# A change to a kernel

A Trainium2 kernel in raw Bass. Each change is traced through the code before it is run; then its result is given, and at the end why.

## The inputs

From the reference program:

~~~python
D_MODEL = 1024
BATCH = 1
SEQ = 512
DEPTH = 2
N_EVEN = (DEPTH + 1) // 2
N_ODD = DEPTH // 2
MEM_LEN = 256
NORM_EPS = 1e-6
MLA_HEADS = 8
MLA_NOPE = 64
MLA_ROPE = 32
MLA_QK = MLA_NOPE + MLA_ROPE
MLA_V = 64
MLA_Q_RANK = 384
MLA_KV_RANK = 256
ROPE_BASE = 10000.0
Q_BLOCK = 128
RW_HEADS = 8
RW_HEAD = 64
RW_DIM = RW_HEADS * RW_HEAD
RW_DECAY_LORA = 64
RW_AAA_LORA = 64
RW_GATE_LORA = 128
RW_LN_EPS = 64e-5
MLA_IN = MLA_Q_RANK + MLA_KV_RANK + MLA_ROPE
RW_IN = 3 * RW_DIM + RW_DECAY_LORA + RW_AAA_LORA + RW_GATE_LORA
EVEN_IN = MLA_IN + RW_IN
EVEN_MIX = MLA_HEADS * MLA_V + RW_DIM
SSM_INNER = 2 * D_MODEL
SSM_HEAD = 64
SSM_HEADS = SSM_INNER // SSM_HEAD
SSM_GROUPS = 4
SSM_STATE = 128
SSM_CONV = 4
SSM_CHUNK = 256
SSM_CONV_DIM = SSM_INNER + 2 * SSM_GROUPS * SSM_STATE
ODD_IN = SSM_INNER + SSM_CONV_DIM + SSM_HEADS
X_HEADS = 4
X_HEAD = 128
X_DIM = X_HEADS * X_HEAD
FFN_HIDDEN = -((-8 * D_MODEL) // (3 * 256)) * 256
CHUNK = 64
HEAD_DIM = 64
H_SPARSE = 8
def setup_inputs(seed=0):
    out = dict(first_inputs(seed))
    for name, value in second_inputs(seed + 1).items():
        if name != "x":
            out[name + "_2"] = value
    return out
def setup_inputs(seed=0):
    import zlib
    import numpy as np
    out = dict(_drawn_inputs(seed))
    spreads = {}
    factors = {'mla_q_norm': 6.497,
     'mla_kv_norm': 4.877,
     'mla_q_hnorm': 6.539,
     'mla_k_hnorm': 7.034,
     'rw_a0': 2.773,
     'rw_ln_b': 4.328,
     'ssm_conv_b': 2.854,
     'xa_norm_x': 6.011,
     'xa_norm_mem': 4.43,
     'xa_q_hnorm': 6.008,
     'xa_k_hnorm': 6.376,
     'mod_b_2': 4.435,
     'norm1_g_2': 7.006,
     'norm2_g_2': 5.481,
     'forget_bias_2': 2.905,
     'conv_b_2': 8.0,
     'final_g_2': 2.729}
    for name, (base, spread) in spreads.items():
        noise = np.random.default_rng([zlib.crc32(name.encode()), seed]).standard_normal(out[name].shape)
        drawn = base * np.exp(spread * noise) if base else spread * noise
        out[name] = jnp.asarray(drawn.astype(out[name].dtype))
    for name, factor in factors.items():
        out[name] = (out[name] * factor).astype(out[name].dtype)
    return out
~~~

## The kernel

This version passes the check below. Parts that the changes do not touch are left out, as marked.

~~~python
from contextlib import ExitStack
import numpy as np
# ... lines 3 to 8 stand in the diff
AX = mybir.AxisListType.X
ds = bass.ds
P = 128
S = 512
ST = S // P
D = 1024
DT = D // P
EPS = 1e-6
NEG = -1e30
MEM = 256
MT = MEM // P
H_MLA, NOPE, ROPE, V_MLA = 8, 64, 32, 64
QK = NOPE + ROPE
Q_RANK, KV_RANK = 384, 256
RW = 512
RT = RW // P
CH = 64
# ... lines 26 to 29 left out
FFN = 2816
FT = FFN // P
HD = 64
N_TOK = 2768
# ... lines 34 to 49 stand in the diff
        return self.last_tiles if self.is_last(c) else self.tiles
    def cols(self, c):
        return self.last if self.is_last(c) else self.width
class Link:
    def __init__(self, eng, sem):
        self.eng, self.sem, self.base, self.n = eng, sem, 0, 0
# ... lines 56 to 58 left out
    def mark(self, ins):
        self.n += 1
        ins.then_inc(self.sem, 1)
    def wait(self):
        self.eng.wait_ge(self.sem, self.base + self.n)
    def begin(self, i, per):
        self.start, self.per, self.n0 = self.n, per, self.n
        self.base, self.n = i * per + self.start, 0
    def end(self, trips):
        assert self.n == self.per, f"{self.n} steps in a turn, {self.per} said"
        self.base, self.n = 0, self.start + trips * self.per
# ... lines 70 to 80 stand in the diff
        self.const_at = A_CONST
# ... lines 82 to 91 stand in the diff
            a = a.rearrange("p (a b c) -> p a b c", a=dims[0], b=dims[1])
        return a
    def const(self, *dims):
        off = self.const_at
        self.const_at += int(np.prod(dims))
        assert self.const_at <= A_WORK, self.const_at
        return self.view(off, *dims)
    def stage(self):
# ... lines 100 to 128 stand in the diff
                        self.load_chunk(sp, w, 2 * i + s, s)
# ... lines 130 to 136 stand in the diff
        if at < len(self.plan):
            for c in range(min(2, self.plan[at].n)):
# ... lines 139 to 145 stand in the diff
        self.k = k
    def __enter__(self):
        k = self.k
        self.free = list(k.pools[k.parity])
        self.ctx = ExitStack()
        self.block = self.ctx.enter_context(k.nc.Block())
        old = k.pools[1 - k.parity]
        @self.block.gpsimd
        def _(pool):
            pool.sem_clear(range(old[0].num, old[-1].num + 1))
# ... lines 156 to 159 left out
    def signals(self, n):
        out, self.free = self.free[:n], self.free[n:]
        return out if n > 1 else out[0]
def turns(eng, w, link=None, per=0):
# ... lines 164 to 176 left out
def project(k, w, matmuls, finish, links=0, before=None, before_links=0):
    nc, PS = k.nc, k.PS
    with k.stage() as st:
        bank_free, act_done, step = st.signals(3)
        k.bank_free = bank_free
        block = st.block
        @block.sync
        def _(sp):
            k.run_loads(sp, w)
        @block.tensor
        def _(pe):
            for c, s, i in turns(pe, w):
                k.wait_loaded(pe, w, c if isinstance(c, int) else (c, i), s)
                for j in range(w.tiles_of(c)):
                    pe.wait_ge(bank_free, c * w.tiles + j + 1)
                    matmuls(pe, c, j, (w.first + s) % 2, s * 4 + j).then_inc(k.tiles_done, 1)
        if before is not None:
            @block.scalar
            def _(act):
                for c, s, i in turns(act, w):
                    for j in range(w.tiles_of(c)):
                        act.wait_ge(k.tiles_done, c * w.tiles + (w.tile0 + j + 1))
                        before(act, c, j, s * 4 + j).then_inc(act_done, 1)
        @block.vector
        def _(dve):
            dve.sem_inc(bank_free, 2 * w.tiles)
            link = Link(dve, step)
            for c, s, i in turns(dve, w, link, 2 * w.tiles * links):
                for j in range(w.tiles_of(c)):
                    if before is not None:
                        dve.wait_ge(act_done, c * w.tiles + j + 1)
# ... lines 208 to 213 stand in the diff
        wt = k.ring(slot, KT, cols)
        m = min(P, cols - j * P)
        for t in range(KT):
# ... lines 217 to 219 left out
def tok_matmuls(k, w, KT, lhs):
    def run(pe, c, j, slot, bank):
        cols = w.cols(c)
# ... lines 223 to 228 left out
def columns(k, W, n_cols, width, last=0, tok=False, col0=0, tok_tiles=ST):
    KT = W.shape[0] // P
    wv = W.rearrange("(t p) n -> p t n", p=P)
# ... lines 232 to 234 left out
    w.width, w.last = width, last
    def load(sp, c, slot, sem):
        cols = w.cols(c)
# ... lines 238 to 252 stand in the diff
    link(dve.reciprocal(r, r))
    link(dve.scalar_tensor_tensor(out=t, in0=v, scalar=-0.5, in1=r, op0=ALU.mult, op1=ALU.mult))
    link(dve.tensor_tensor(t, t, r, ALU.mult))
    link(dve.scalar_tensor_tensor(out=r, in0=t, scalar=1.5, in1=r, op0=ALU.add, op1=ALU.mult))
def norm(k, src, T, group, dst, sq, n_sq, ones, dim, eps=EPS, width=S, gain=None, shift=None, r=None, eps_op=ALU.add):
    nc, PS = k.nc, k.PS
# ... lines 259 to 261 left out
    with k.stage() as st:
        squared, summed, mean_ready, root_ready, sq_free, step, rr, done = st.signals(8)
        block = st.block
# ... lines 265 to 267 left out
        def apply(dve, link, g):
            dve.wait_ge(root_ready, g + 1)
            inverse_root(dve, link, mean(g % 2), r(g % 2), r(2)[:, 0:width])
            for t in range(g * group, (g + 1) * group):
                if dst(t) is not src(t):
                    dve.wait_ge(sq_free, T if n_sq >= T else t + 1)
# ... lines 274 to 281 left out
                ins.then_inc(done, 1)
        @block.scalar
        def _(act):
            for t in range(T):
                if t >= n_sq:
                    act.wait_ge(sq_free, t - n_sq + 1)
                act.activation(sq(t % n_sq), src(t), ACT.Square).then_inc(squared, 1)
                if (t + 1) % group == 0 and t // group >= 1:
                    root(act, t // group - 1)
            root(act, G - 1)
        @block.tensor
        def _(pe):
            for t in range(T):
                g = t // group
                if t % group == 0 and g >= 2:
                    pe.wait_ge(mean_ready, g - 1)
                pe.wait_ge(squared, t + 1)
                pe.matmul(PS[:, g % 2, 0:width], ones, sq(t % n_sq), start=t % group == 0,
                          stop=t % group == group - 1).then_inc(sq_free, 1)
# ... lines 301 to 311 left out
def head_norm(k, src, H, dk, gain, tiles, tmp, r):
# ... lines 313 to 317 left out
    with k.stage() as st:
        mean_ready, root_ready, step = st.signals(3)
        block = st.block
# ... lines 321 to 331 left out
        def _(act):
            act.wait_ge(mean_ready, 1)
            act.activation(r, mean, ACT.Sqrt).then_inc(root_ready, 1)
def to_features(k, src, F, dst, tiles=ST):
    nc, PS = k.nc, k.PS
    with k.stage() as st:
        turned, taken = st.signals(2)
        block = st.block
        @block.tensor
        def _(pe):
            for f in range(F):
                if f >= 4:
                    pe.wait_ge(taken, f - 3)
                for t in range(tiles):
                    m = pe.transpose(PS[:, f % 4, t * P:(t + 1) * P], src[:, t, f * P:(f + 1) * P], k.ident)
                m.then_inc(turned, 1)
        @block.vector
        def _(dve):
            for f in range(F):
                dve.wait_ge(turned, f + 1)
                dve.tensor_copy(dst(f), PS[:, f % 4, 0:tiles * P]).then_inc(taken, 1)
def attention(k, heads, dk, load_q, load_k, v_of, dv, out_of, scale, work, key_tiles, mask=None):
    nc, PS = k.nc, k.PS
    KT = key_tiles(ST - 1)
    at = work
# ... lines 357 to 368 left out
    QB, KB, SB, TB, OB = 0, 1, (2, 3), (4, 5), (6, 7)
    with k.stage() as st:
        staged, turned, q_up, k_up, scored, peaked, expd, p_turned, p_up, mixed, out_done, step = st.signals(12)
        block = st.block
# ... lines 373 to 406 left out
        def _(act):
            with act.Fori(0, heads) as h:
                act.wait_ge(turned, h + 1)
                act.activation(qT[0:dk, :], PS[0:dk, QB, :], ACT.Copy, scale=scale).then_inc(q_up, 1)
                def exps(t):
# ... lines 412 to 415 left out
                    src = sm[t % 2][:, 0:n] if mask else PS[:, SB[t % 2], 0:n]
                    act.activation(prob[t % 2][:, 0:n], src, ACT.Exp, bias=top[:, t:t + 1],
                                   accum_out=total[:, t:t + 1]).then_inc(expd, 1)
                def up(t):
# ... lines 420 to 430 left out
        def _(dve):
            link = Link(dve, step)
            per = ST * 2
# ... lines 434 to 467 left out
def setup(k):
    nc, dram, PS = k.nc, k.dram, k.PS
# ... lines 470 to 477 left out
        k.cols[name] = sum(r[2] for r in rows)
# ... lines 479 to 494 left out
    k.par = k.const(n_rows)
    k.bc = {}
# ... lines 497 to 502 left out
        k.bc[name] = k.const(ap.shape[0])
    k.dcol = k.const(INNER // P)
    k.dt_bias, k.a_neg = k.const(1), k.const(1)
    k.pos = [k.const(ST), k.const(ST)]
    HALF = [ROPE // 2, 8]
# ... lines 508 to 513 stand in the diff
    at = A_WORK + n_tiles * P + (ST + MT) * D
    pos_i = [k.view(at + ST * i, ST) for i in range(2)]
    freq = [k.view(at + 8, ROPE // 2), k.view(at + 8 + ROPE // 2, 8)]
    ang, turn, red = (k.view(at + 64 + i * 128, ST * (ROPE // 2)) for i in range(3))
    ROWS, N_DMA = [], 0
    with k.stage() as st:
        rows_in, x_ready, small_in, shapes, base_ready, turned, taken, step, sin_ready, ang_ready, rows_zero = st.signals(11)
        block = st.block
        at_row = 0
        for name, ap, n in rows:
            done = 0
            while done < n:
                m = min(n - done, P - at_row % P)
                ROWS.append((at_row // P, at_row % P, m, ap[done:done + m, :]))
                at_row, done = at_row + m, done + m
        @block.sync
        def _(sp):
            sp.dma_start(x_in, dram["x"][0].rearrange("(t p) n -> p t n", p=P)).then_inc(x_ready, 16)
            sp.dma_start(mem_in, dram["mem"][0].rearrange("(t p) n -> p t n", p=P)).then_inc(x_ready, 16)
            k.load_first(sp, 0)
        @block.scalar
        def _(act):
# ... lines 536 to 538 left out
            for name, ap in bcast:
                act.dma_start(k.bc[name], ap.partition_broadcast(P)).then_inc(small_in, 16)
            for dst, name in ((k.dt_bias, "ssm_dt_bias"), (k.a_neg, "ssm_a_log")):
                act.dma_start(dst[0:SSM_H, :], dram[name][0].rearrange("(p a) -> p a", a=1)).then_inc(small_in, 16)
# ... lines 543 to 547 left out
            for n in range(2):
# ... lines 549 to 552 left out
                act.activation(k.cos[n].rearrange("p t h -> p (t h)"), turn[:, 0:m], ACT.Sin).then_inc(sin_ready, 1)
# ... lines 554 to 583 left out
            select(k.upper, ALU.is_ge, 0.0, 0, [[1, P]], -1)
            pool.wait_ge(base_ready, step_n)
            pool.tensor_copy(k.headones, k.blocks).then_inc(shapes, 1)
# ... lines 587 to 592 stand in the diff
                if n >= 4:
                    pe.wait_ge(taken, n - 3)
# ... lines 595 to 610 left out
        def _(dve):
# ... lines 612 to 618 left out
            for t in range(n_tiles):
# ... lines 620 to 622 left out
                dve.tensor_copy(k.par[:, t * P:t * P + m], PS[:, n % 4, 0:m]).then_inc(taken, 1)
# ... lines 624 to 657 left out
def col(k, name, t=0):
    c = k.cols[name]
    if isinstance(t, int):
        return k.par[:, c + t:c + t + 1]
    return k.par[:, ds(t + c, 1)]
def rms_mem(k):
    sq = k.view(A_WORK, 8, MEM)
    r = k.view(A_WORK + 8 * MEM, 5, MEM)
    norm(k, lambda t: k.memT[:, t, :], DT, DT, lambda t: k.memT[:, t, :], lambda t: sq[:, t, :], 8, k.ones, D,
         width=MEM, r=lambda g: r[:, g, :])
# ... lines 668 to 671 left out
def tile(a, n):
    return a[:, n:n + 1, :] if isinstance(n, int) else a[:, ds(n, 1), :]
def rope(k, v, n, first, half, cos, sin, tmp):
# ... lines 675 to 680 left out
    with k.stage() as st:
        step = st.signals(1)
# ... lines 683 to 692 left out
def seq(k, steps):
    with k.stage() as st:
        step = st.signals(1)
        @st.block.vector
        def _(dve):
            link = Link(dve, step)
            for f in steps:
                link(f(dve))
def add_to_x(k, KT, rhs, w, gate=None):
    def finish(dve, link, c, j, bank):
        x = tile(k.X, c * w.tiles + j)
        if gate is None:
            return dve.tensor_tensor(x, k.PS[:, bank:bank + 1, :], x, ALU.add)
# ... lines 706 to 711 stand in the diff
    def __call__(self, *dims):
        a = self.k.view(self.at, *dims)
        self.at += int(np.prod(dims))
        return a
def cross_attention(k, l, w):
# ... lines 717 to 728 left out
    attention(k, X_H, X_HD,
              lambda dve, h, dst: dve.tensor_copy(dst, q[:, :, ds(h * X_HD, X_HD)]),
              lambda dve, h, dst: dve.tensor_copy(dst, kv[:, :, ds(h * X_HD, X_HD)]),
              lambda h, c: kv[:, c, ds(h * X_HD + 512, X_HD)], X_HD,
# ... lines 733 to 751 stand in the diff
        d = dram
        plan = {}
        def add(name, W, n_cols, width, **kw):
            plan[name] = columns(k, W, n_cols, width, **kw)
# ... lines 756 to 778 stand in the diff
        k.plan_weights(list(plan.values()))
        setup(k)
        rms_mem(k)
        if "even" in parts:
            even(k, plan)
# ... lines 784 to 797 stand in the diff
        finish(k, out, last=stop is None)
def finish(k, out, last):
    nc, PS = k.nc, k.PS
    src = k.X
    if last:
        rms_x(k, lambda t: col(k, "final_g_2", t))
        src = k.H
    y = k.view(A_WORK, ST, D)
    with k.stage() as st:
# ... lines 807 to 819 left out
        def _(dve):
            for n in range(2 * ST):
                dve.wait_ge(turned, n + 1)
                dve.tensor_copy(y[:, n // 2, (n % 2) * 512:(n % 2 + 1) * 512], PS[:, n % 4, :]).then_inc(taken, 1)
        @st.block.sync
        def _(sp):
            for t in range(ST):
                sp.wait_ge(taken, 2 * t + 2)
                sp.dma_start(out[0, t * P:(t + 1) * P, :], y[:, t, :]).then_inc(stored, 16)
            sp.wait_ge(stored, 16 * ST)
# ... lines 830 to 855 left out
    for t0, T, name in ((0, 3, "mla_q_norm"), (3, 2, "mla_kv_norm")):
# ... lines 857 to 884 left out
def rwkv(k, p, y, at):
    nc, PS = k.nc, k.PS
# ... lines 887 to 891 left out
    w2, a2, g2 = take(RW), take(RW), take(RW)
# ... lines 893 to 898 left out
        loaded, shifted, bent, made, taken, step = st.signals(6)
        block = st.block
        @block.sync
        def _(sp):
            sp.dma_start(w2[0:64, :], k.dram["rw_w2"][0]).then_inc(loaded, 16)
            sp.dma_start(a2[64:128, :], k.dram["rw_a2"][0]).then_inc(loaded, 16)
            sp.dma_start(g2, k.dram["rw_g2"][0]).then_inc(loaded, 16)
        @block.vector
        def _(dve):
            link = Link(dve, step)
            link.mark(dve.tensor_tensor(diff[:, :, 1:S], p[:, :, 0:S - 1], p[:, :, 1:S], ALU.subtract))
            link(dve.tensor_scalar(diff[:, :, 0:1], p[:, :, 0:1], -1.0, None, ALU.mult))
            for t in [12, 13] + list(range(12)):
                dve.scalar_tensor_tensor(out=p[:, t, :], in0=diff[:, t, :], scalar=col(k, "rw_mu", t), in1=p[:, t, :],
                                         op0=ALU.mult, op1=ALU.add).then_inc(shifted, 1)
            dve.memset(reset, 1.0)
# ... lines 915 to 960 left out
        summed, taken, e_ready, e_used, step, c_ready = st.signals(6)
        @st.block.tensor
        def _(pe):
            for t in range(RT):
                pe.matmul(PS[:, t, :], k.headones, bonus[:, t, :], start=True, stop=True).then_inc(summed, 1)
        @st.block.scalar
        def _(act):
            act.activation(e, c, ACT.Exp).then_inc(e_ready, 1)
            act.wait_ge(e_used, 1)
            act.activation(e, c, ACT.Exp, scale=-1.0).then_inc(e_ready, 1)
            act.wait_ge(c_ready, 1)
            act.wait_ge(e_used, 2)
            act.activation(e, c, ACT.Exp).then_inc(e_ready, 1)
# ... lines 974 to 993 left out
        def _(pe):
            for t in range(RT):
                pe.matmul(PS[:, t, :], k.headones, y[:, t, :], start=True, stop=True).then_inc(summed, 1)
        @st.block.vector
        def _(dve):
            dve.wait_ge(summed, RT)
            for t in range(RT):
                dve.scalar_tensor_tensor(out=y[:, t, :], in0=PS[:, t, :], scalar=-1.0 / CH, in1=y[:, t, :],
                                         op0=ALU.mult, op1=ALU.add)
# ... lines 1003 to 1007 left out
def recurrence(k, ka, kb, kk, kr, kv, lam, y, at):
    nc, PS = k.nc, k.PS
    NP = RT
    take = Region(k, at)
    bd = {n: take(NP, P) for n in ("a", "b", "k", "r", "v")}
    A, AT = [take(NP, P) for _ in range(2)], [take(NP, P) for _ in range(2)]
    KT, BR, KR, TT = (take(NP, P) for _ in range(4))
    V, S0, W, U = (take(NP, CH) for _ in range(4))
    BTOK, KTOK, YBD = take(NP, P), take(NP, P), take(NP, P)
    assert take.at <= at + 9500, take.at - at
    src = {"a": ka, "b": kb, "k": kk, "r": kr, "v": kv}
# ... lines 1019 to 1031 left out
        made, shaped, copied, zeroed = st.signals(4)
# ... lines 1033 to 1126 left out
                shape("A", dve.tensor_tensor(A[0], bank(0), masked(k.below), ALU.mult))
# ... lines 1128 to 1132 left out
                shape("KT", dve.tensor_tensor(KT, bank(2), masked(k.above), ALU.mult))
# ... lines 1134 to 1162 left out
    W = d["od_w_in"][0]
# ... lines 1164 to 1168 left out
    nc, PS = k.nc, k.PS
# ... lines 1170 to 1181 left out
    def before(act, c, j, bank):
        n = c * 4 + j
        act.wait_ge(k.bank_free, c * 4 + j + 1)
        return act.activation(tile(taps, bank), PS[:, bank:bank + 1, :], ACT.Identity, bias=col(k, "ssm_conv_b", n),
                              scale=col(k, "ssm_conv_w3", n))
    def finish(dve, link, c, j, bank):
        n = c * 4 + j
        for lag in (1, 2):
# ... lines 1190 to 1193 left out
        link(dve.scalar_tensor_tensor(out=v, in0=PS[:, bank, 0:S - 3], scalar=col(k, "ssm_conv_w0", n), in1=v,
                                      op0=ALU.mult, op1=ALU.add))
        return dve.tensor_copy(tile(xbc, n), tile(taps, bank))
    project(k, w, fm_matmuls(k, w, DT, h), finish, links=3, before=before)
# ... lines 1198 to 1201 left out
        bent, used, dt_step, dt_act, step = st.signals(5)
# ... lines 1203 to 1266 left out
    sg = k.view(x_tok_at, 8, S)
# ... lines 1268 to 1274 left out
    project(k, w, fm_matmuls(k, w, DT, h), finish_z, links=1, before=before_z)
# ... lines 1276 to 1280 left out
def state_space(k, xbc, x_tok, cum, cum_tok, dt, at):
    nc, PS = k.nc, k.PS
    take = Region(k, at)
    WIDE = sum(S - t * P for t in range(ST))
    off = [sum(S - u * P for u in range(t)) for t in range(ST)]
# ... lines 1286 to 1292 left out
    with k.stage() as st:
        staged, made, cb_done, row_ready, spread, seg_ready, expd, m_ready, mixed, y_done, step, x_staged = st.signals(12)
        @st.block.tensor
        def _(pe):
            with pe.Fori(0, GROUPS) as g:
# ... lines 1298 to 1307 left out
                def mix(e):
                    pe.wait_ge(x_staged, g * (HG // 2) + (e // 2 + 1))
                    pe.wait_ge(m_ready, g * HG + (e + 1))
                    half, bank = e % 2, 4 + (e // 2) % 4
# ... lines 1312 to 1321 left out
        def _(act):
            with act.Fori(0, GROUPS) as g:
                for e in range(HG):
                    act.wait_ge(seg_ready, g * HG + (e + 1))
                    act.activation(dec[e % 2], dec[e % 2], ACT.Exp).then_inc(expd, 1)
        @st.block.vector
        def _(dve):
            link = Link(dve, step)
            with dve.Fori(0, GROUPS) as g:
# ... lines 1331 to 1336 left out
                for t in range(ST):
                    dve.wait_ge(made, g * ST + (t + 1))
# ... lines 1339 to 1342 left out
                def row(e):
                    dve.tensor_scalar(one_row[e % 2][0:SSM_H, :], cum[0:SSM_H, :],
                                      k.ident[0:SSM_H, ds(g * HG + e, 1)], None, ALU.mult).then_inc(row_ready, 1)
# ... lines 1346 to 1374 left out
                        if e // 2 + 1 < HG // 2:
                            stage_x(e // 2 + 1)
                out(HG // 2 - 1)
# ... lines 1378 to 1394 stand in the diff
        wt = k.ring(slot, DT, 512)
        for t in range(DT):
            ins = pe.matmul(PS[:, bank, 0:1], wt[:, t, j * P:(j + 1) * P], k.par[:, c0 + t:c0 + t + 1],
                            start=t == 0, stop=t == DT - 1)
        return ins
# ... lines 1400 to 1406 stand in the diff
                lambda dve: dve.tensor_tensor(gain, gain, k.par[:, n0:n0 + DT], ALU.mult)])
    rms_x(k, lambda t: k.gain1[:, t:t + 1], shift=lambda t: mod_col(0, t))
    take = Region(k)
    T = take(ST, N_TOK)
# ... lines 1411 to 1415 left out
    for first, heads in ((0, 8), (OFF_KA, 1), (OFF_QI, 8), (OFF_KI, 1)):
# ... lines 1417 to 1449 left out
    def gate(act, c, j, bank):
        act.wait_ge(k.bank_free, c * 4 + j + 1)
        return act.activation(bent[:, bank, :], PS[:, bank, :], ACT.Sigmoid)
# ... lines 1453 to 1462 left out
        link(dve.tensor_tensor(gb, gb, PS[:, bank:bank + 1, :], ALU.mult))
        return dve.tensor_tensor(ya, ya, gb, ALU.add)
# ... lines 1465 to 1499 stand in the diff
    DW = 80
    qs, qT, kT = take(ST, DW), take(S), take(S)
    rel = [take(S) for _ in range(2)]
    N = ST
    with k.stage() as st:
        staged, turned, q_up, scored, bent, added, k_turned, k_up, ready = st.signals(9)
# ... lines 1506 to 1523 left out
        def _(act):
            act.sem_inc(bent, ST)
            with act.Fori(0, 8) as h:
                act.wait_ge(turned, h + 1)
                act.activation(qT[0:HD, :], PS[0:HD, 0, :], ACT.Copy).then_inc(q_up, 1)
                for t in range(ST):
                    n = (t + 1) * P
                    act.wait_ge(scored, h * N + t + 1)
                    act.wait_ge(added, h * N + t + 1)
                    act.activation(rel[t % 2][:, 0:n], PS[:, 2 + t, 0:n], ACT.Relu, scale=HD ** -0.5).then_inc(bent, 1)
        @st.block.vector
        def _(dve):
            dve.sem_inc(added, 2)
# ... lines 1537 to 1550 left out
def top_keys(k, score, at):
    TAKEN = -3e38
    eight = k.view(at, ST, 8)
    with k.stage() as st:
        step, = (st.signals(1),)
# ... lines 1556 to 1574 left out
def forget_sums(k, T, cum, l, at):
    nc, PS = k.nc, k.PS
    a, b = k.view(at, ST, 8), k.view(at + 32, ST, 8)
    bias = k.bc[f"forget_bias{l}"].unsqueeze(1).to_broadcast([P, ST, 8])
    with k.stage() as st:
        step, ready, bent, summed = st.signals(4)
# ... lines 1581 to 1594 left out
        def _(act):
            act.wait_ge(ready, 1)
            act.activation(b, b, ACT.Exp).then_inc(bent, 1)
            act.wait_ge(ready, 2)
            act.activation(b, b, ACT.Ln).then_inc(bent, 1)
        @st.block.tensor
        def _(pe):
            pe.wait_ge(ready, 3)
            for t in range(ST):
                for u in range(t + 1):
                    m = pe.matmul(PS[:, 0, t * 8:(t + 1) * 8], k.upper if u == t else k.ones, a[:, u, :],
                                  start=u == 0, stop=u == t)
            m.then_inc(summed, 1)
# ... lines 1608 to 1611 left out
    arrays, dram = {}, {}
# ... lines 1613 to 1615 left out
        dram[name] = nc.dram_tensor(f"in_{name}", a.shape, mybir.dt.from_np(a.dtype), kind="ExternalInput").ap()
# ... lines 1617 to 1620 left out
~~~

## The check

Each version is built for the chip and then run in the instruction-level simulator with its race detector on. The run must end, and the outputs must be finite and agree with the reference within bounds. A version can fail by a data race, a semaphore race, a deadlock, NaN or inf, wrong values, a read of memory that it has not written, or a refusal by the build. The simulator fills memory that was never written with NaN and refuses most reads of bytes that still belong to an earlier tile.

## Change 1, to the kernel above

~~~diff
--- before.py
+++ after.py
@@ -3,6 +3,7 @@
 import concourse.bass as bass
 from concourse import mybir
 F32 = mybir.dt.float32
+F32R = mybir.dt.float32r
 I32 = mybir.dt.int32
 ALU = mybir.AluOpType
 ACT = mybir.ActivationFunctionType
@@ -34,16 +35,18 @@
 TOPK = 128
 OFF_KA, OFF_VA, OFF_QI, OFF_KI, OFF_WI, OFF_QF, OFF_KF, OFF_VF, OFF_FF = (
     512, 576, 640, 1152, 1216, 1224, 1736, 2248, 2760)
-SLOT = 5632
+SLOT = 4096
 A_X, A_H, A_RING = 0, 4096, 8192
 A_CONST = A_RING + 2 * SLOT
-A_WORK = A_CONST + 5700
+A_WORK = A_CONST + 5760
 A_END = 53150
+SPLIT = 26624
 class Weights:
     def __init__(self, chunks, full, tiles, last_tiles, load, dmas=1):
         self.n, self.full, self.tiles, self.load, self.dmas = chunks, full, tiles, load, dmas
         self.last_tiles = last_tiles
         self.pairs = full // 2
+        self.split = False
     def is_last(self, c):
         return isinstance(c, int) and c == self.n - 1 and self.full < self.n
     def tiles_of(self, c):
@@ -70,11 +73,16 @@
 class K:
     def __init__(self, nc, ctx, dram):
         self.nc, self.dram = nc, dram
-        self.A = ctx.enter_context(nc.sbuf_tensor("arena", [P, A_END], F32))
+        self.A = ctx.enter_context(nc.sbuf_tensor("kept", [P, A_WORK], F32))
+        base = nc.sbuf_base
+        self.W = ctx.enter_context(nc.sbuf_tensor("work", [P, A_END - A_WORK], F32))
+        self.R = nc.alloc_sbuf_tensor_at("work_split", [P, SPLIT], F32R, offset=base)
+        assert nc.sbuf_base == base + 4 * (A_END - A_WORK)
         self.PS = ctx.enter_context(nc.psum_tensor("banks", [P, 8, 512], F32))
         self.pools = [[nc.alloc_semaphore(f"stage{q}_signal{i}") for i in range(14)] for q in range(2)]
         self.weights_loaded = [nc.alloc_semaphore(f"weights_loaded{i}") for i in range(2)]
         self.tiles_done = nc.alloc_semaphore("tiles_done")
+        self.tiles_split = nc.alloc_semaphore("tiles_split")
         self.parity = 0
         self.X = self.view(A_X, 8, 512)
         self.H = self.view(A_H, 8, 512)
@@ -82,10 +90,15 @@
         self.cols = {}
         self.plan = []
         self.at = 0
-    def view(self, off, *dims):
+    def split_view(self, off, *dims):
+        return self.view(off, *dims, of=self.R)
+    def view(self, off, *dims, of=None):
         n = int(np.prod(dims))
-        assert off + n <= A_END, (off, dims)
-        a = self.A[:, off:off + n]
+        assert off + n <= (A_WORK if off < A_WORK else A_END), (off, dims)
+        if off >= A_WORK:
+            off -= A_WORK
+            of = of or self.W
+        a = (of or self.A)[:, off:off + n]
         if len(dims) == 2:
             a = a.rearrange("p (a b) -> p a b", a=dims[0])
         elif len(dims) == 3:
@@ -100,29 +113,39 @@
         return Stage(self)
     def plan_weights(self, plan):
         first, in_slot, ends = 0, [0, 0], []
-        tiles = 0
+        tiles, split = 1, 1
         for w in plan:
-            w.first, w.before, w.tile0 = first, list(in_slot), tiles
+            w.first, w.before, w.tile0, w.split0 = first, list(in_slot), tiles, split
             w.ends_before = list(ends)
             for c in range(w.n):
                 in_slot[(first + c) % 2] += 16 * w.dmas
                 tiles += w.tiles_of(c)
-                ends.append(tiles)
+                if w.split:
+                    split += w.tiles_of(c)
+                ends.append((self.tiles_split, split) if w.split else (self.tiles_done, tiles))
             first += w.n
         self.plan = plan
     def ring(self, slot, *dims):
         return self.view(A_RING + slot * SLOT, *dims)
     def load_chunk(self, sp, w, c, s):
         slot = (w.first + s) % 2
+        done, at = (self.tiles_split, w.split0) if w.split else (self.tiles_done, w.tile0)
         if isinstance(c, int):
-            ends = w.ends_before + [w.tile0 + w.tiles * (m + 1) for m in range(w.n)]
+            ends = w.ends_before + [(done, at + w.tiles * (m + 1)) for m in range(w.n)]
             if w.first + c >= 2:
-                sp.wait_ge(self.tiles_done, ends[w.first + c - 2])
+                sp.wait_ge(*ends[w.first + c - 2])
         else:
-            sp.wait_ge(self.tiles_done, w.tile0 + w.tiles * (c - 1))
+            sp.wait_ge(done, at + w.tiles * (c - 1))
         w.load(sp, c, slot, self.weights_loaded[slot])
-    def run_loads(self, sp, w):
-        if w.pairs > 1:
+    def run_loads(self, sp, w, rider=None):
+        if rider:
+            assert w.pairs * 2 + 1 >= w.n
+            rider.load(sp, 0)
+            rider.load(sp, 1)
+            for c in range(2, w.n):
+                self.load_chunk(sp, w, c, c % 2)
+                rider.load(sp, c)
+        elif w.pairs > 1:
             if w.pairs > 2:
                 with sp.Fori(1, w.pairs) as i:
                     for s in range(2):
@@ -130,7 +153,7 @@
             else:
                 for s in range(2):
                     self.load_chunk(sp, w, 2 + s, s)
-        for c in range(max(2 * w.pairs, 2), w.n):
+        for c in range(w.n if rider else max(2 * w.pairs, 2), w.n):
             self.load_chunk(sp, w, c, c % 2)
         self.load_first(sp, self.plan.index(w) + 1)
     def load_first(self, sp, at):
@@ -139,7 +162,11 @@
                 self.load_chunk(sp, self.plan[at], c, c % 2)
     def wait_loaded(self, eng, w, c, s):
         slot = (w.first + s) % 2
-        turn = c // 2 if isinstance(c, int) else c[1]
+        turn = c // 2 if isinstance(c, int) else c[1] if isinstance(c, tuple) else None
+        if turn is None:
+            assert w.dmas * 8
+            eng.wait_ge(self.weights_loaded[slot], c * (8 * w.dmas) + (w.before[slot] + 8 * w.dmas * (2 - s)))
+            return
         eng.wait_ge(self.weights_loaded[slot], w.before[slot] + 16 * w.dmas * (turn + 1))
 class Stage:
     def __init__(self, k):
@@ -208,6 +235,125 @@
                     else:
                         dve.wait_ge(k.tiles_done, c * w.tiles + (w.tile0 + j + 1))
                     finish(dve, link, c, j, s * 4 + j).then_inc(bank_free, 1)
+def walk(eng, w, link=None, per=0):
+    loop = min((w.n - 1) // 2, w.pairs)
+    if loop > 1:
+        with eng.Fori(0, loop) as i:
+            if link:
+                link.begin(i, per)
+            for s in range(2):
+                for j in range(w.tiles):
+                    yield (2 * i + s, s, j), ((2 * i + s, s, j + 1) if j + 1 < w.tiles else (2 * i + (s + 1), 1 - s, 0))
+            if link:
+                link.end(loop)
+    rest = [(c, c % 2, j) for c in range(2 * loop if loop > 1 else 0, w.n) for j in range(w.tiles_of(c))]
+    yield from zip(rest, rest[1:] + [None])
+class Rider:
+    def __init__(self, k, W, chunk0, slot_at, out, bias, x):
+        self.k, self.chunk0, self.out, self.bias, self.x = k, chunk0, out, bias, x
+        self.slot = k.view(slot_at, DT, 512)
+        self.W = W.rearrange("(t p) n -> p t n", p=P)
+    def signals(self, st):
+        self.loaded, self.made, self.added = st.signals(3)
+    def load(self, sp, c):
+        if c >= 1:
+            sp.wait_ge(self.made, c)
+        sp.dma_start(self.slot, self.W[:, :, ds((c + self.chunk0) * 512, 512)]).then_inc(self.loaded, 16)
+    def multiply(self, pe, c):
+        pe.wait_ge(self.loaded, 16 * c + 16)
+        pe.wait_ge(self.added, c + 1)
+        for j in range(4):
+            for t in range(DT):
+                m = pe.matmul(self.k.PS[:, 7, j:j + 1], self.slot[:, t, j * P:(j + 1) * P], self.x[:, t:t + 1],
+                              start=t == 0, stop=t == DT - 1)
+        m.then_inc(self.made, 1)
+    def add(self, dve, c):
+        dve.wait_ge(self.made, c + 1)
+        n = (c + self.chunk0) * 4
+        dve.tensor_tensor(self.out[:, ds(n, 4)], self.k.PS[:, 7, 0:4], self.bias[:, ds(n, 4)], ALU.add).then_inc(self.added, 1)
+def project_split(k, w, KT, hi, lo, wt_at, finish, links=0, before=None, rider=None):
+    nc, PS = k.nc, k.PS
+    assert w.split
+    halves = k.split_view(wt_at, 4, KT, P)
+    def bank_of(s, j):
+        return j if w.tiles == 4 else w.tiles * s + j
+    prime = w.tiles if w.tiles == 4 else 2 * w.tiles
+    def source(c, s, j):
+        return k.ring((w.first + s) % 2, KT, w.cols(c))[:, :, j * P:(j + 1) * P]
+    with k.stage() as st:
+        bank_free, act_done, step, rounded = st.signals(4)
+        k.bank_free = bank_free
+        if rider:
+            rider.signals(st)
+        block = st.block
+        assert w.tiles % 2 == 0
+        @block.sync
+        def _(sp):
+            k.run_loads(sp, w, rider)
+        @block.tensor
+        def _(pe):
+            for (c, s, j), _next in walk(pe, w):
+                n = c * w.tiles + j
+                pe.wait_ge(k.tiles_split, n + (w.split0 + 1))
+                pe.wait_ge(bank_free, n + 1)
+                if rider and j == 0:
+                    rider.multiply(pe, c)
+                whi, wlo = halves[:, 2 * (j % 2)], halves[:, 2 * (j % 2) + 1]
+                bank = PS[:, bank_of(s, j)]
+                for t in range(KT):
+                    pe.matmul(bank, whi[:, t], hi(t), start=t == 0, stop=False)
+                    pe.matmul(bank, whi[:, t], lo(t), start=False, stop=False)
+                    m = pe.matmul(bank, wlo[:, t], hi(t), start=False, stop=t == KT - 1)
+                m.then_inc(k.tiles_done, 1)
+        @block.scalar
+        def _(act):
+            def ahead(c, s, j):
+                k.wait_loaded(act, w, c, s)
+                n = c * w.tiles + j
+                if not isinstance(n, int) or n >= 2:
+                    act.wait_ge(k.tiles_done, n + (w.tile0 - 1))
+                act.activation(halves[:, 2 * (j % 2)], source(c, s, j), ACT.Copy).then_inc(rounded, 1)
+            ahead(0, 0, 0)
+            for (c, s, j), nxt in walk(act, w):
+                if nxt:
+                    ahead(*nxt)
+                if before is not None:
+                    act.wait_ge(k.tiles_done, c * w.tiles + (w.tile0 + j + 1))
+                    before(act, c, j, bank_of(s, j)).then_inc(act_done, 1)
+        @block.vector
+        def _(dve):
+            dve.sem_inc(bank_free, prime)
+            if rider:
+                dve.sem_inc(rider.added, 1)
+            link = Link(dve, step)
+            def ahead(c, s, j):
+                n = c * w.tiles + j
+                dve.wait_ge(rounded, n + 1)
+                dve.tensor_tensor(halves[:, 2 * (j % 2) + 1], source(c, s, j), halves[:, 2 * (j % 2)],
+                                  ALU.subtract).then_inc(k.tiles_split, 1)
+            ahead(0, 0, 0)
+            for (c, s, j), nxt in walk(dve, w, link, 2 * w.tiles * links):
+                if nxt:
+                    ahead(*nxt)
+                if before is not None:
+                    dve.wait_ge(act_done, c * w.tiles + j + 1)
+                else:
+                    dve.wait_ge(k.tiles_done, c * w.tiles + (w.tile0 + j + 1))
+                finish(dve, link, c, j, bank_of(s, j)).then_inc(bank_free, 1)
+                if rider and j == 0:
+                    rider.add(dve, c)
+def split(k, T, src, hi, lo):
+    with k.stage() as st:
+        rounded = st.signals(1)
+        @st.block.scalar
+        def _(act):
+            for t in range(T):
+                act.activation(hi(t), src(t), ACT.Copy).then_inc(rounded, 1)
+        @st.block.vector
+        def _(dve):
+            for t in range(T):
+                dve.wait_ge(rounded, t + 1)
+                dve.tensor_tensor(lo(t), src(t), hi(t), ALU.subtract)
 def fm_matmuls(k, w, KT, rhs):
     def run(pe, c, j, slot, bank):
         cols = w.cols(c)
@@ -238,15 +384,16 @@
         sp.dma_start(k.ring(slot, KT, cols), wv[:, :, ds(c * width + col0, cols)]).then_inc(sem, 16)
     w.load = load
     return w
-def column_pairs(k, W, half, width=256):
+def column_pairs(k, W, half, width=256, chunk0=0, chunks=None):
     KT = W.shape[0] // P
     wv = W.rearrange("(t p) n -> p t n", p=P)
     def load(sp, c, slot, sem):
         dst = k.ring(slot, KT, 2 * width)
         for i in range(2):
             sp.dma_start(dst[:, :, i * width:(i + 1) * width],
-                         wv[:, :, ds(c * width + i * half, width)]).then_inc(sem, 16)
-    w = Weights(half // width, half // width, 2 * width // P, 0, load, dmas=2)
+                         wv[:, :, ds(c * width + (i * half + chunk0 * width), width)]).then_inc(sem, 16)
+    n = chunks or half // width
+    w = Weights(n, n, 2 * width // P, 0, load, dmas=2)
     w.width, w.last = 2 * width, 0
     return w
 def inverse_root(dve, link, v, r, t):
@@ -508,6 +655,7 @@
     k.cos = [k.const(ST, h) for h in HALF]
     k.sin = [k.const(ST, h) for h in HALF]
     k.memT = k.const(DT, MEM)
+    k.mod, k.gain1, k.gain2 = [k.const(48) for _ in range(2)], k.const(DT), k.const(DT)
     staging = k.view(A_WORK, n_tiles, P)
     x_in = k.view(A_WORK + n_tiles * P, ST, D)
     mem_in = k.view(A_WORK + n_tiles * P + ST * D, MT, D)
@@ -587,6 +735,8 @@
         @block.tensor
         def _(pe):
             n = 0
+            pe.sem_inc(k.tiles_done, 1)
+            pe.sem_inc(k.tiles_split, 1)
             pe.wait_ge(shapes, 1)
             pe.wait_ge(x_ready, 32)
             for f in range(DT):
@@ -706,6 +856,14 @@
         return dve.scalar_tensor_tensor(out=x, in0=k.PS[:, bank:bank + 1, :], scalar=gate(c * w.tiles + j), in1=x,
                                         op0=ALU.mult, op1=ALU.add)
     project(k, w, fm_matmuls(k, w, KT, rhs), finish)
+def add_to_x_split(k, KT, hi, lo, w, wt_at, gate=None):
+    def finish(dve, link, c, j, bank):
+        x = tile(k.X, c * w.tiles + j)
+        if gate is None:
+            return dve.tensor_tensor(x, k.PS[:, bank:bank + 1, :], x, ALU.add)
+        return dve.scalar_tensor_tensor(out=x, in0=k.PS[:, bank:bank + 1, :], scalar=gate(c * w.tiles + j), in1=x,
+                                        op0=ALU.mult, op1=ALU.add)
+    project_split(k, w, KT, hi, lo, wt_at, finish)
 class Region:
     def __init__(self, k, at=A_WORK):
         self.k, self.at = k, at
@@ -733,19 +891,49 @@
               lambda h, t: o[:, t:t + 1, ds(h * X_HD, X_HD)], X_HD ** -0.5, take.at, lambda t: MT)
     to_features(k, o, 4, lambda f: oT[:, f, :])
     add_to_x(k, 4, lambda t: oT[:, t, :], w[2])
-def ffn(k, l, w):
+FFN_HALVES = ((0, 6), (6, 5))
+def add_ffn(k, plan, name, up, down):
+    for n, (c0, m) in enumerate(FFN_HALVES):
+        plan[f"{name}_up{n}"] = column_pairs(k, up, FFN, chunk0=c0, chunks=m)
+        plan[f"{name}_down{n}"] = columns(k, down[c0 * 256:(c0 + m) * 256, :], D, 256)
+        for which in ("up", "down"):
+            plan[f"{name}_{which}{n}"].split = True
+def feed_forward(k, plan, name, hooks, gate=None, mod=None):
+    at = A_WORK
+    h_hi, h_lo = k.split_view(at, DT, S), k.split_view(at + DT * S, DT, S)
+    M = FFN_HALVES[0][1] * 2
+    hid_hi, hid_lo = (k.split_view(at + (2 * DT + i * M) * S, M, S) for i in range(2))
+    wt_at = at + (2 * DT + 2 * M) * S
+    mod_at = wt_at + 4 * M * P
+    split(k, DT, lambda t: k.H[:, t, :], lambda t: h_hi[:, t, :], lambda t: h_lo[:, t, :])
+    for n, (c0, m) in enumerate(FFN_HALVES):
+        rider = None
+        if mod is not None:
+            cc, bc = k.cols["c_2"], k.cols[f"mod_b_2{mod}"]
+            rider = Rider(k, k.dram["mod_w_2"][mod], c0, mod_at, k.mod[mod], k.par[:, bc:bc + 48], k.par[:, cc:cc + DT])
+        before, finish, links = hooks(hid_hi, hid_lo, c0 * 2)
+        project_split(k, plan[f"{name}_up{n}"], DT, lambda t: h_hi[:, t, :], lambda t: h_lo[:, t, :], wt_at,
+                      finish, links=links, before=before, rider=rider)
+        add_to_x_split(k, 2 * m, lambda t: hid_hi[:, t, :], lambda t: hid_lo[:, t, :], plan[f"{name}_down{n}"], wt_at, gate)
+def swiglu_hooks(k):
+    def hooks(hid_hi, hid_lo, tile0):
+        sg = k.H
+        def before(act, c, j, bank):
+            act.wait_ge(k.bank_free, c * 4 + (j + 3 if j < 2 else j + 1))
+            return act.activation(sg[:, bank, :], k.PS[:, bank, :], ACT.Sigmoid if j < 2 else ACT.Copy)
+        def finish(dve, link, c, j, bank):
+            if j < 2:
+                return dve.tensor_tensor(sg[:, bank, :], sg[:, bank, :], k.PS[:, bank, :], ALU.mult)
+            dve.wait_ge(k.bank_free, c * 4 + (4 + j - 1))
+            n = c * 2 + (j - 2)
+            link(dve.tensor_tensor(sg[:, bank, :], sg[:, bank - 2, :], sg[:, bank, :], ALU.mult))
+            link(dve.tensor_copy(tile(hid_hi, n), tile(sg, bank)))
+            return dve.tensor_tensor(tile(hid_lo, n), tile(sg, bank), tile(hid_hi, n), ALU.subtract)
+        return before, finish, 1
+    return hooks
+def ffn(k, plan, l):
     rms_x(k, lambda t: col(k, f"ffn_norm{l}", t))
-    hid, sg = k.view(A_WORK, FT, S), k.view(A_WORK + FT * S, 8, S)
-    def before(act, c, j, bank):
-        act.wait_ge(k.bank_free, c * 4 + j + 3 if j < 2 else c * 4 + j + 1)
-        return act.activation(sg[:, bank, :], k.PS[:, bank, :], ACT.Sigmoid if j < 2 else ACT.Copy)
-    def finish(dve, link, c, j, bank):
-        if j < 2:
-            return dve.tensor_tensor(sg[:, bank, :], sg[:, bank, :], k.PS[:, bank, :], ALU.mult)
-        dve.wait_ge(k.bank_free, c * 4 + (8 + j - 1))
-        return dve.tensor_tensor(tile(hid, c * 2 + (j - 2)), sg[:, bank - 2:bank - 1, :], sg[:, bank:bank + 1, :], ALU.mult)
-    project(k, w[0], fm_matmuls(k, w[0], DT, lambda t: k.H[:, t, :]), finish, before=before)
-    add_to_x(k, FT, lambda t: hid[:, t, :], w[1])
+    feed_forward(k, plan, f"ffn{l}", swiglu_hooks(k), mod=l)
 def build(nc, dram, out, stop=None, dump=None):
     with ExitStack() as ctx:
         k = K(nc, ctx, dram)
@@ -756,23 +944,20 @@
         def add_cross(l):
             add(f"xq{l}", d["xa_wq"][l], 512, 512, tok=True)
             add(f"xkv{l}", d["xa_wkv"][l], 1024, 512, tok=True, tok_tiles=MT)
-            add(f"xo{l}", d["xa_wo"][l], 1024, 1024)
-        def add_ffn(l):
-            plan[f"w13{l}"] = column_pairs(k, d["ffn_w13"][l], FFN)
-            add(f"w2{l}", d["ffn_w2"][l], 1024, 256)
+            add(f"xo{l}", d["xa_wo"][l], 1024, 512)
         parts = stop.split(",") if stop else ["even", "x0", "f0", "odd", "x1", "f1", "s0", "s1"]
         if "even" in parts:
             add_even(k, plan, d)
         if "x0" in parts:
             add_cross(0)
         if "f0" in parts:
-            add_ffn(0)
+            add_ffn(k, plan, "ffn0", d["ffn_w13"][0], d["ffn_w2"][0])
         if "odd" in parts:
             add_odd(k, plan, d)
         if "x1" in parts:
             add_cross(1)
         if "f1" in parts:
-            add_ffn(1)
+            add_ffn(k, plan, "ffn1", d["ffn_w13"][1], d["ffn_w2"][1])
         for l in range(2):
             if f"s{l}" in parts:
                 add_second(k, plan, d, l)
@@ -784,14 +969,13 @@
         if "x0" in parts:
             cross_attention(k, 0, [plan["xq0"], plan["xkv0"], plan["xo0"]])
         if "f0" in parts:
-            ffn(k, 0, [plan["w130"], plan["w20"]])
+            ffn(k, plan, 0)
         if "odd" in parts:
             odd(k, plan)
         if "x1" in parts:
             cross_attention(k, 1, [plan["xq1"], plan["xkv1"], plan["xo1"]])
         if "f1" in parts:
-            ffn(k, 1, [plan["w131"], plan["w21"]])
-        k.mod, k.gain1, k.gain2 = k.const(48), k.const(DT), k.const(DT)
+            ffn(k, plan, 1)
         for l in range(2):
             if f"s{l}" in parts:
                 second(k, plan, l)
@@ -1378,17 +1562,16 @@
                 link.n = 3
                 link.end(GROUPS)
 def add_second(k, plan, d, l):
-    plan[f"mod{l}"] = columns(k, d["mod_w_2"][l], 6 * D, 512)
+    plan[f"mod{l}"] = columns(k, d["mod_w_2"][l], 512, 512, col0=6 * D - 512)
     plan[f"tok{l}"] = columns(k, d["w_in_2"][l], 2560, 512, last=N_TOK - 2560, tok=True)
     plan[f"gate{l}"] = columns(k, d["w_in_2"][l], 2 * D, 512, col0=N_TOK)
     plan[f"ba{l}"] = columns(k, d["w_branch_a_2"][l], D, 512)
     plan[f"bb{l}"] = columns(k, d["w_branch_b_2"][l], D, 512)
     plan[f"wout{l}"] = columns(k, d["w_out_2"][l], D, 512)
-    plan[f"up{l}"] = column_pairs(k, d["w_up_2"][l], FFN)
-    plan[f"down{l}"] = columns(k, d["w_down_2"][l], D, 256)
+    add_ffn(k, plan, f"conv{l}", d["w_up_2"][l], d["w_down_2"][l])
 def second(k, plan, l):
     nc, PS = k.nc, k.PS
-    mod = k.mod
+    mod = k.mod[l]
     w = plan[f"mod{l}"]
     c0 = k.cols["c_2"]
     def matvec(pe, c, j, slot, bank):
@@ -1400,7 +1583,7 @@
     def mod_col(i, t):
         return mod[:, i * DT + t:i * DT + t + 1] if isinstance(t, int) else mod[:, ds(t + i * DT, 1)]
     project(k, w, matvec, lambda dve, link, c, j, bank: dve.tensor_tensor(
-        mod_col(0, c * 4 + j), PS[:, bank, 0:1], col(k, f"mod_b_2{l}", c * 4 + j), ALU.add))
+        mod_col(0, 44 + j), PS[:, bank, 0:1], col(k, f"mod_b_2{l}", 44 + j), ALU.add))
     for gain, i, name in ((k.gain1, 1, "norm1_g_2"), (k.gain2, 4, "norm2_g_2")):
         n0 = k.cols[f"{name}{l}"]
         seq(k, [lambda dve: dve.tensor_scalar(gain, mod[:, i * DT:(i + 1) * DT], 1.0, None, ALU.add),
@@ -1465,35 +1648,37 @@
     project(k, w, fm_matmuls(k, w, 4, lambda t: oT[1][:, t, :]), mix_b, links=1)
     add_to_x(k, DT, lambda t: G[:, t, :], plan[f"wout{l}"], gate=lambda t: mod_col(2, t))
     rms_x(k, lambda t: k.gain2[:, t:t + 1], shift=lambda t: mod_col(3, t))
-    conv_ffn(k, plan, l)
-    add_to_x(k, FT, lambda t: k.view(A_WORK, FT, S)[:, t, :], plan[f"down{l}"], gate=lambda t: mod_col(5, t))
-def conv_ffn(k, plan, l):
+    feed_forward(k, plan, f"conv{l}", conv_hooks(k, l), gate=lambda t: mod_col(5, t))
+def conv_hooks(k, l):
     PS = k.PS
-    hid, cv, sg = k.view(A_WORK, FT, S), k.view(A_WORK + FT * S, 8, S), k.view(A_WORK + (FT + 8) * S, 4, S)
-    w = plan[f"up{l}"]
-    def at(c, j):
-        return c * 2 + (j if j < 2 else FT + j - 2)
-    def sgt(bank, j):
-        return sg[:, 2 * (bank // 4) + j, :]
-    def before(act, c, j, bank):
-        if j >= 2:
-            act.wait_ge(k.bank_free, c * 4 + (8 + j - 1))
-            act.activation(sgt(bank, j - 2), cv[:, bank - 2, :], ACT.Sigmoid)
-        act.wait_ge(k.bank_free, c * 4 + j + 3 if j < 2 else c * 4 + j + 1)
-        return act.activation(tile(cv, bank), PS[:, bank:bank + 1, :], ACT.Identity, bias=col(k, f"conv_b_2{l}", at(c, j)),
-                              scale=col(k, f"conv_w_2{l}2", at(c, j)))
-    def finish(dve, link, c, j, bank):
-        def tap(lag):
-            v = cv[:, bank, lag:S]
-            return dve.scalar_tensor_tensor(out=v, in0=PS[:, bank, 0:S - lag], scalar=col(k, f"conv_w_2{l}{2 - lag}", at(c, j)),
-                                            in1=v, op0=ALU.mult, op1=ALU.add)
-        link(tap(1))
-        if j < 2:
-            return tap(2)
-        link(tap(2))
-        link(dve.tensor_tensor(cv[:, bank - 2, :], cv[:, bank - 2, :], sgt(bank, j - 2), ALU.mult))
-        return dve.tensor_tensor(tile(hid, c * 2 + (j - 2)), tile(cv, bank - 2), tile(cv, bank), ALU.mult)
-    project(k, w, fm_matmuls(k, w, DT, lambda t: k.H[:, t, :]), finish, links=2, before=before)
+    def hooks(hid_hi, hid_lo, tile0):
+        cv, sg = k.H, k.H[:, 4:8, :]
+        def at(c, j):
+            return c * 2 + (tile0 + (j if j < 2 else FT + j - 2))
+        def before(act, c, j, bank):
+            if j >= 2:
+                act.wait_ge(k.bank_free, c * 4 + (4 + j - 1))
+                act.activation(sg[:, j - 2, :], cv[:, j - 2, :], ACT.Sigmoid)
+            act.wait_ge(k.bank_free, c * 4 + (j + 3 if j < 2 else j + 1))
+            return act.activation(tile(cv, bank), PS[:, bank:bank + 1, :], ACT.Identity,
+                                  bias=col(k, f"conv_b_2{l}", at(c, j)), scale=col(k, f"conv_w_2{l}2", at(c, j)))
+        def finish(dve, link, c, j, bank):
+            def tap(lag):
+                v = cv[:, bank, lag:S]
+                return dve.scalar_tensor_tensor(out=v, in0=PS[:, bank, 0:S - lag],
+                                                scalar=col(k, f"conv_w_2{l}{2 - lag}", at(c, j)), in1=v,
+                                                op0=ALU.mult, op1=ALU.add)
+            link(tap(1))
+            if j < 2:
+                return tap(2)
+            n = c * 2 + (j - 2)
+            link(tap(2))
+            link(dve.tensor_tensor(cv[:, bank - 2, :], cv[:, bank - 2, :], sg[:, j - 2, :], ALU.mult))
+            link(dve.tensor_tensor(cv[:, bank, :], cv[:, bank - 2, :], cv[:, bank, :], ALU.mult))
+            link(dve.tensor_copy(tile(hid_hi, n), tile(cv, bank)))
+            return dve.tensor_tensor(tile(hid_lo, n), tile(cv, bank), tile(hid_hi, n), ALU.subtract)
+        return before, finish, 3
+    return hooks
 def index_scores(k, T, score, at):
     nc, PS = k.nc, k.PS
     take = Region(k, at)
~~~

### Trace

1. Hunks in order.
 - `SLOT` 5632→4096, const room 5700→5760. The arena becomes `kept`, `work` and an F32R alias `work_split`. New semaphore `tiles_split`.
 - `view` picks a tensor by offset.
 - `plan_weights`/`load_chunk` keep two counters, starting at 1. `run_loads` takes a rider. `wait_loaded` takes a symbolic chunk.
 - New `walk`, `Rider` (bank 7), `project_split`, `split`; `column_pairs` gains `chunk0`.
 - `k.mod` etc. move into `setup`, and PE primes both counters there.
 - `ffn` and `conv_ffn` become `feed_forward` with hooks, scratch in `k.H`. `xo` gets two chunks; `mod{l}` loads only the last 512 columns.

2. Space. `A_CONST` = 8192+8192 = 16384, `A_WORK` = 22144, work = 53150−22144 = 31006 words (27994 before). `feed_forward`: h 2×4096, hid 2×12×512 = 12288, halves 4×12×128 = 6144, sum 26624 = `SPLIT`. The rider slot adds 4096: 30720 ≤ 31006. Total bytes stay 53150×4 = 212600, under about 208 KiB. Constants grow by 112−64 = 48 against 60 more words. `nc.sbuf_base == base + 4 * (A_END - A_WORK)` compares with 124024 bytes, not a multiple of 32; whether the allocator pads is not printed, so no verdict rests on it.

3. Does every chunk fit 4096? Printed ones: 8×512 = 4096, up pairs 8×512, down 12×256 = 3072, xo 4×512. The even and odd widths stand in left-out lines.

4. Counters. With the prime, tile m of a weight is done at `tile0 + m + 1`, and `tile0` includes the 1. `ends` stores `(tiles_split, split)` for split weights. Load of chunk 2 of a 4-tile up waits `split0 + 4`, that is, all of chunk 0 split. Are both readers of the ring slot finished then? DVE increments after its subtract, which waited on `rounded` from ACT's copy. Both have read. The primes come from PE in the setup block, long before DVE increments in a later block.

5. `walk`. Up with n = 6: loop = min(2, 3) = 2, so chunks 0..3 loop and 4, 5 follow. n = 5: loop 2, then chunk 4. Tile (2i+1, j=3) names `2 * i + (s + 1)`, slot 0; at i = 1 that is (4,0,0), the first of `rest`. Down: 4 chunks, loop 1, wholly static. `wait_loaded` symbolic, c = 2i+s: 8d(2i+s)+8d(2−s) = 16d(i+1), equal to the int branch.

6. Halves. Two buffers by `j % 2`; tiles per chunk is even, so this is the parity of n. ACT's `ahead` waits `tiles_done >= n + tile0 - 1`, which is tile n−2 finished on PE. At i = 0, n = 1 this asks `tile0`, already met because of the prime. DVE reading the old hi half is ordered too: PE waited `tiles_split` for n−2. DVE's lo half follows `rounded` n+1. The Trainium skill (PSUM) has MATMULs complete in program order, so the last matmul's increment covers the tile.

7. PSUM. Up uses banks 0..3, prime 4: tile 4 waits `bank_free` 5 = finish of tile 0. Down uses `2s+j`, prime 4, same distance. The rider uses bank 7, which up never touches. Each column's group ends before the next starts, so clearing bits over the bank loses no partial sum. ACT reads a bank in `before`; DVE reads it only after `act_done`.

8. Could it deadlock? ACT runs ahead(n+1) (needs tile n−1 done), then before(n). DVE runs ahead(n+1) (needs ACT's ahead(n+1)), then finish(n). PE tile n needs split n and finish n−4. before(n) needs finish n−2 at most. All dependencies point backwards. SP: rider.load(0), rider.load(1) waits `made` 1; PE reaches multiply(0) with preloaded chunk 0, `added` primed to 1. load_chunk(c) waits split of c−2, then rider.load(c) waits `made` c, given at chunk c−1, whose loads were issued earlier. Last: c = 5 needs multiply(4), whose load is already issued. No cycle.

9. Rider data. load(c) overwrites the single slot after `made` c; multiply(c) waits `added` c+1 = add(c−1) done, so bank 7 is consumed. Outputs: chunks 0..5 and 6..10 give columns 0..43; `second` writes `44 + j` from column 5632. All 48 are written before `k.gain1` is formed.

10. Swiglu scratch. `sg = k.H`, copied to `h_hi`/`h_lo` in the earlier `split` stage. before(c, j<2) waits 4c+j+3 = finish(c−1, j+2), the last reader of sg[j]; j ≥ 2 waits 4c+j+1 = finish(c−1, j). At c = 0 these are 3 or 4, primed. finish j ≥ 2 waits 4c+4+j−1 = finish(c, j−2), which orders DVE's own read. Links: two at j = 2 and 3, 4 a chunk, 8 a turn = 2×4×1.

11. Conv. Links: 1+1+5+5 = 12 a chunk, 24 = 2×4×3. sg[j−2] is rewritten after finish(c, j−2), later than finish(c−1, j). DVE multiplies cv[j−2] by sg[j−2] only after `act_done` of tile j; the increment sits on the second ACTIVATE and the sigmoid precedes it. Does that cover the sigmoid? The Trainium skill (TensorE) states ACT is strict FIFO, and the sigmoid is ahead of the ACTIVATE that carries the increment, so the increment covers it. The block had this same pair of activations with one increment before, but its neighbours have changed only by `ahead`, which precedes both.

12. Values and indices. hid tile `c*2+(j-2)` is local, 0..11 and 0..9; down slices rows c0*256, KT 12 and 10. `at` adds tile0 = 12 in the second half. hi·hi + hi·lo + lo·hi drops only lo·lo. All F32R operands are written through F32R views by ACT or DVE. X accumulates two gated partial sums, linear in the gate.

13. Weighing. No fault appears in the printed lines. The riskiest new access is the halves overwrite, closed by `act.wait_ge(k.tiles_done, n + (w.tile0 - 1))`. Remaining doubt is the builder: the base assertion, the alias and the unseen chunk widths. A pass is expected.

Verdict before the run: it passes the check (chance of passing: 82 in 100).

### Result

The version passed the check.

## Why change 1 passed

A near version was refused by the build:

~~~text
AssertionError: SBUF tensor arena_split_49 offset=16481 not aligned to 32
  line 1797, in kernel: build(nc, dram, out)
  line 933, in build: k = K(nc, ctx, dram)
  line 77, in __init__: self.R = nc.alloc_sbuf_tensor_at("arena_split", [P, A_END], F32R, offset=base)
~~~

From that version to this one:

~~~diff
--- before.py
+++ after.py
@@ -41,4 +41,5 @@
 A_WORK = A_CONST + 5760
 A_END = 53150
+SPLIT = 26624
 class Weights:
     def __init__(self, chunks, full, tiles, last_tiles, load, dmas=1):
@@ -73,7 +74,9 @@
     def __init__(self, nc, ctx, dram):
         self.nc, self.dram = nc, dram
+        self.A = ctx.enter_context(nc.sbuf_tensor("kept", [P, A_WORK], F32))
         base = nc.sbuf_base
-        self.A = ctx.enter_context(nc.sbuf_tensor("arena", [P, A_END], F32))
-        self.R = nc.alloc_sbuf_tensor_at("arena_split", [P, A_END], F32R, offset=base)
+        self.W = ctx.enter_context(nc.sbuf_tensor("work", [P, A_END - A_WORK], F32))
+        self.R = nc.alloc_sbuf_tensor_at("work_split", [P, SPLIT], F32R, offset=base)
+        assert nc.sbuf_base == base + 4 * (A_END - A_WORK)
         self.PS = ctx.enter_context(nc.psum_tensor("banks", [P, 8, 512], F32))
         self.pools = [[nc.alloc_semaphore(f"stage{q}_signal{i}") for i in range(14)] for q in range(2)]
@@ -92,5 +95,8 @@
     def view(self, off, *dims, of=None):
         n = int(np.prod(dims))
-        assert off + n <= A_END, (off, dims)
+        assert off + n <= (A_WORK if off < A_WORK else A_END), (off, dims)
+        if off >= A_WORK:
+            off -= A_WORK
+            of = of or self.W
         a = (of or self.A)[:, off:off + n]
         if len(dims) == 2:
@@ -253,5 +259,5 @@
         if c >= 1:
             sp.wait_ge(self.made, c)
-        sp.dma_start(self.slot, self.W[:, :, (self.chunk0 + c) * 512:(self.chunk0 + c + 1) * 512]).then_inc(self.loaded, 16)
+        sp.dma_start(self.slot, self.W[:, :, ds((c + self.chunk0) * 512, 512)]).then_inc(self.loaded, 16)
     def multiply(self, pe, c):
         pe.wait_ge(self.loaded, 16 * c + 16)
@@ -264,6 +270,6 @@
     def add(self, dve, c):
         dve.wait_ge(self.made, c + 1)
-        n = (self.chunk0 + c) * 4
-        dve.tensor_tensor(self.out[:, n:n + 4], self.k.PS[:, 7, 0:4], self.bias[:, n:n + 4], ALU.add).then_inc(self.added, 1)
+        n = (c + self.chunk0) * 4
+        dve.tensor_tensor(self.out[:, ds(n, 4)], self.k.PS[:, 7, 0:4], self.bias[:, ds(n, 4)], ALU.add).then_inc(self.added, 1)
 def project_split(k, w, KT, hi, lo, wt_at, finish, links=0, before=None, rider=None):
     nc, PS = k.nc, k.PS
~~~

The delicate place is the second name for the same bytes: `work_split`, an F32R tensor placed by hand over `work`. The message gives the rule: a tensor placed at a given offset must start at a multiple of 32, and `offset=16481` is refused.

The near version took `base = nc.sbuf_base` before any arena was allocated, so it passed 16481 straight to `alloc_sbuf_tensor_at`.

The passing version allocates `kept`, `[P, A_WORK]`, first and reads `base` after it. `kept` holds 22144×4 = 88576 bytes, which is 32×2768, so its end is aligned if its start is. The builder accepted the offset, so `base` was aligned; that `sbuf_tensor` rounds its own start up is likely, not printed.

`assert nc.sbuf_base == base + 4 * (A_END - A_WORK)` then ties `work` to `base`: padding put in front of `work` would move its end and stop the build. `view` subtracts `A_WORK` for both names, so one offset means the same bytes in `work` and `work_split`.

The near version also sliced `out` and `bias` in `Rider.add` with a chunk index that is symbolic on DVE, where this one uses `ds`; the build stopped earlier, so that is not run.

The trace in hindsight. Recounted: `A_WORK` 22144, `SPLIT` 26624, rider end 30720 of 31006, links 8 and 24, rider columns 0..43.

Steps 4 to 11 carried the forecast, above all step 6's `n + (w.tile0 - 1)`. Step 2 came near the place where the near version broke: it weighed the size 124024 against 32 in the assertion, but did not ask whether `base` itself, the offset handed to the alias, is a multiple of 32.

The result settles the assertion and the alias for the build. Step 3 left the even and odd chunk widths to unseen lines. Step 11's sigmoid rests on ACT being strict FIFO, with the increment on the later ACTIVATE; the simulator accepts it, which decides nothing for the chip.

To carry over. When a change lays a second, differently typed tensor over an arena at an offset read from the allocator, check that this offset is a multiple of 32 at the moment it is read, and that the aliased tensor really starts there.
